# A change to a kernel

A Trainium2 kernel in raw Bass. Each change is traced through the code before it is run; then its result is given, and at the end why.

## The inputs

From the reference program:

~~~python
D_MODEL = 1024
BATCH = 1
SEQ = 512
DEPTH = 1
DEC_BATCH = 8
DEC_SEQ = 1
PAST_LEN = 2048
PAGE_SIZE = 128
HEAD_DIM = 64
GDN_HEADS = 8
FOX_HEADS = 8
GDN_WIDTH = GDN_HEADS * HEAD_DIM
FOX_WIDTH = FOX_HEADS * HEAD_DIM
MIX_WIDTH = GDN_WIDTH + FOX_WIDTH
CONV_WIDTH = 4
GDN_CHUNK = 64
FOX_BLOCK = 128
PROJ_SPLITS = (GDN_WIDTH, GDN_WIDTH, GDN_WIDTH, GDN_WIDTH, GDN_HEADS, GDN_HEADS, FOX_WIDTH, FOX_WIDTH, FOX_WIDTH, FOX_HEADS)
PROJ_WIDTH = 4 * GDN_WIDTH + 2 * GDN_HEADS + 3 * FOX_WIDTH + FOX_HEADS
PEER_HEADS = 8
N_KEYS = 128
N_EXPERTS = N_KEYS * N_KEYS
PEER_TOPK = 16
PEER_DK_HALF = 128
PEER_BLOCK = 256
N_MOD = 6
EPS = 1e-6
kernel_name = 'hymba_gdn_fox_peer_adaln_step'
~~~

The reference program's inputs, by name, type and shape:

~~~text
x_prompt: float32 [1, 512, 1024]
x_sample: float32 [8, 1, 1024]
cache_k: float32 [1, 160, 128, 8, 64]
cache_v: float32 [1, 160, 128, 8, 64]
cache_logf: float32 [1, 160, 128, 8]
state_conv: float32 [1, 8, 3, 1536]
state_delta: float32 [1, 8, 8, 64, 64]
page_table: int32 [8, 16]
c_prompt: float32 [1, 1024]
c_sample: float32 [8, 1024]
w_mod: float32 [1, 1024, 6144]
b_mod: float32 [1, 6144]
w_in: float32 [1, 1024, 3608]
conv_w: float32 [1, 4, 1536]
a_log: float32 [1, 8]
dt_bias: float32 [1, 8]
gdn_norm_w: float32 [1, 64]
fox_fb: float32 [1, 8]
w_out: float32 [1, 1024, 1024]
peer_wq: float32 [1, 1024, 2048]
peer_subkeys: float32 [1, 8, 2, 128, 128]
peer_u: float32 [1, 16384, 1024]
peer_v: float32 [1, 16384, 1024]
final_norm_w: float32 [1024]
~~~

## The kernel

This version passes the check below. Parts that the changes do not touch are left out, as marked.

~~~python
from contextlib import ExitStack
from dataclasses import dataclass
import concourse.bass as bass
from concourse import mybir
F32 = mybir.dt.float32
U32 = mybir.dt.uint32
I32 = mybir.dt.int32
ALU = mybir.AluOpType
ACT = mybir.ActivationFunctionType
AXX = mybir.AxisListType.X
P = 128
D_MODEL, SEQ, NB = 1024, 512, 8
HEADS, HD = 8, 64
WID = HEADS * HD
PAGES = 16
KT = D_MODEL // P
TILES = SEQ // P
TOK = SEQ + NB
CONV = 3 * WID
TAPS = 4
NEXP, NKEY, TOPK, PH = 16384, 128, 16, 8
# ... lines 22 to 27 left out
LATE = 1
# ... lines 29 to 44 left out
def hybrid_decoder_step(nc, a, o):
    ctx = ExitStack()
    with ctx:
        sems = {}
        def S(name):
            if name not in sems:
                sems[name] = ctx.enter_context(nc.semaphore(name))
            return sems[name]
        def sb(name, shape, dt=F32):
            return ctx.enter_context(nc.sbuf_tensor(name, shape, dt))
        def dram(name, shape):
            return nc.dram_tensor(name, shape, F32, kind="Internal").ap()
        ident = sb("ident", [P, P])
# ... lines 58 to 65 left out
        HT = sb("HT", [P, KT, TOK])
        MV = sb("MV", [P, 4, D_MODEL])
        RQ64 = sb("RQ64", [P, 328])
        R1 = sb("R1", [P, 14336])
        R2 = sb("R2", [P, 14700])
        banks = [ctx.enter_context(nc.psum_tensor(f"bank{i}", [P, 512], F32)) for i in range(8)]
        def part(_t, _at, _n, /, **dims):
            v = _t[:, _at:_at + _n]
            if not dims:
                return v
            names = list(dims)
            return v.rearrange(f"row ({' '.join(names)}) -> row {' '.join(names)}", **{k: dims[k] for k in names[1:]})
        GT = part(R1, 0, 6144, t=TILES, c=CONV)
        GZ = [part(R1, 6144 + (t + 3) % TILES * WID, WID) for t in range(TILES)]
# ... lines 80 to 136 left out
        PVA = part(small, 896, 32, b=NB, j=4)
        W = [part(R2, n * 4096, 4096, k=KT, n=512) for n in range(2)]
# ... lines 139 to 145 stand in the diff
        X1 = part(R1, 8320, 2048, n=2, d=D_MODEL)
        LB = [[part(R2, b * 3584 + i * 512, 512, m=4, c=P) for i in range(7)] for b in range(2)]
# ... lines 148 to 155 left out
        def gates_of(i):
            return GZ[i] if i < LATE else LATE_GATES
        H2 = [part(R2, 10240, 1024), MV[:, 3, :]]
        HS2 = part(R2, 12652, 1024)
# ... lines 160 to 168 stand in the diff
        V16 = part(R1, 10880, 32, p=2, n=16)
        I16 = R1[:, 10912:10944].bitcast(U32).rearrange("q (p n) -> q p n", p=2)
        IF = part(R1, 10944, 32, p=2, n=16)
# ... lines 172 to 197 left out
        def h2_rows(t):
            return H2[t % 2] if t < TILES else HS2[0:NB, :]
        def x1_rows(t):
            return X1[:, t % 2, :] if t < TILES else XS1[0:NB, :]
# ... lines 202 to 217 left out
        SS = small[:, 540:560]
# ... lines 219 to 239 left out
        CWN = small[0:48, 896:1024]
# ... lines 241 to 253 left out
        mod_d = dram("mod_d", [9, 6 * D_MODEL])
        scs_d = dram("scs_d", [NB, 2048])
        pick_d = dram("pick_d", [2, NB * PH, TOPK])
        gt_d = dram("gt_d", [TILES, P, CONV])
        gz_d = dram("gz_d", [TILES, P, WID])
        pools = {"A": [0, 1, 2], "V": [3], "D": [4, 5, 6, 7]}
        taken = {"A": 0, "V": 0, "D": 0}
        job_of = {}
        newest = [None]
        last_job = []
        def take_bank(job, pool):
            n = taken[pool]
            taken[pool] += 1
            size = len(pools[pool])
            b = pools[pool][n % size]
            if n >= size:
                nc.tensor.wait_ge(S(f"bank{b}_free"), n // size)
            job_of[job] = (b, n // size + 1)
            newest[0] = job
            return banks[b]
        def full_bank(eng, job):
            b, use = job_of[job]
            eng.wait_ge(S(f"bank{b}_full"), use)
            return banks[b]
        def job_done(eng, job):
            b, use = job_of[job]
            eng.wait_ge(S(f"bank{b}_full"), use)
        def job_read(eng, job):
            b, use = job_of[job]
            eng.wait_ge(S(f"bank{b}_free"), use)
        def full(job):
            return S(f"bank{job_of[job][0]}_full")
        def free(job):
            return S(f"bank{job_of[job][0]}_free")
# ... lines 288 to 298 left out
        before = [next((m for m in range(n - 1, -1, -1) if slot_of[m] == slot_of[n]), None) for n in range(len(chunks))]
# ... lines 300 to 322 left out
            w_parts += [(tile, "wo", c) for c in range(2)] + [(tile, "wq", c) for c in range(4)]
# ... lines 324 to 337 left out
        STEPS = 16
        UNITS = TILES * PH
# ... lines 340 to 364 left out
        def nth_norm(name):
            return 5 + NORMS.index(name)
        def nth_h2(t):
            return 5 + t
        SAMPLES = UNITS
        units = list(range(28)) + [SAMPLES] + list(range(28, UNITS))
        steps_ = [(n, s_) for n in units for s_ in range(NB if n == SAMPLES else STEPS)]
        at_step = {step_: g for g, step_ in enumerate(steps_)}
        AHEAD, BEHIND = 3, 2
        events = range(len(steps_) + BEHIND)
        def step_at(e):
            return steps_[e] if 0 <= e < len(steps_) else (None, None)
# ... lines 377 to 385 left out
        def _(pe):
            def mm(out, lhsT, rhs, start=True, stop=True, sem=None, **k):
                i = nc.tensor.matmul(out, lhsT, rhs, start=start, stop=stop, **k)
                if sem is not None:
                    i.then_inc(sem, 1)
                return i
            def tr(out, in_, sem=None):
                n = in_.shape[0]
                i = nc.tensor.transpose(out, in_, ident[0:n, 0:n])
                if sem is not None:
                    i.then_inc(sem, 1)
# ... lines 397 to 403 left out
            pe.wait_ge(S("silu_c"), 1)
            b = take_bank("cT", "A")
# ... lines 406 to 412 stand in the diff
                b = take_bank(("mod", j), "D")
                for k in range(KT):
# ... lines 415 to 419 left out
            def mod_spread(j):
                pe.wait_ge(S("mod_row"), 4 * j + 4)
                b = take_bank(("mp", j), "A")
                for g in range(4):
                    mm(b[:, g * P:(g + 1) * P], ident[:, 32 * g:32 * g + 1].to_broadcast([P, P]), MR(j), sem=full(("mp", j)) if g == 3 else None)
                b = take_bank(("ms", j), "A")
                for g in range(4):
                    mm(b[0:NB, g * P:(g + 1) * P], ident[:, 32 * g + 1:32 * g + 9], MR(j), sem=full(("ms", j)) if g == 3 else None)
# ... lines 428 to 433 left out
            def first_turn(t):
                n = P if t < 4 else NB
                pe.wait_ge(S("h_ready"), t + 1)
# ... lines 437 to 631 left out
            def decay(i, hb):
                b = take_bank(("dec", i, hb), "D")
                for m, h in enumerate(range(hb, HEADS, 2)):
                    mm(b[:, m * P:(m + 1) * P], G[:, i, h:h + 1].to_broadcast([P, P]), upper[:, :],
                       sem=full(("dec", i, hb)) if m == 3 else None)
# ... lines 637 to 699 left out
            def state_step(i):
                b = take_bank(("dS", i), "D")
                for j in range(4):
                    mm(b[:, j * P:(j + 1) * P], delta(i).kG[:, j * P:(j + 1) * P], delta(i).VN[:, 2 * j:2 * j + 2, :].rearrange("p h d -> p (h d)"),
                       sem=full(("dS", i)) if j == 3 else None)
            def out_turn(i, half):
# ... lines 706 to 710 left out
                job = ("oT", i, half)
# ... lines 712 to 715 left out
            def mix_part(t, c, w, ks, last=None):
                n = P if t < 4 else NB
                job = ("wo", c, t)
# ... lines 719 to 754 left out
            def second_turn(t, half):
# ... lines 756 to 760 left out
                job = ("h2T", t, half)
# ... lines 762 to 764 left out
            def query_part(i, c, j, w, ks):
                n = P if i < TILES - 1 else P + NB
                job = ("qT", i, c, j)
# ... lines 768 to 772 left out
            def scores(i, c):
# ... lines 774 to 776 left out
                for j in range(4):
                    mm(b[:, j * P:(j + 1) * P], QT[:, c * 4 + j, 0:P], KEYT[:, c * 4 + j, :], sem=full(("score", i, c)) if j == 3 else None)
                if i == TILES - 1:
                    b = take_bank(("score", 4, c), "D")
                    for j in range(4):
                        mm(b[0:NB, j * P:(j + 1) * P], QT[:, c * 4 + j, P:P + NB], KEYT[:, c * 4 + j, :], sem=full(("score", 4, c)) if j == 3 else None)
# ... lines 783 to 798 left out
            def head_scores(h):
# ... lines 800 to 802 left out
                for x in range(2):
                    mm(b[:, x * P:(x + 1) * P], QT[:, 2 * h + x, 0:P], KEYT[:, 2 * h + x, :], sem=full(("score", 0, 0, h)) if x else None)
# ... lines 805 to 817 left out
            w = w_slot(pe, 0, "wq", 1)
            for j in range(4):
# ... lines 820 to 827 stand in the diff
                        if j == 4:
                            pe.wait_ge(S("sample_attention"), 1)
                    w = w_slot(pe, i, "wo", c) if q == 0 else W[w_parts.index((i, "wo", c)) % 2]
# ... lines 831 to 862 left out
            def sample_row(t, half):
                b = take_bank(("row", t, half), "D")
                mm(b[:, :], ident[0:NB, t:t + 1].to_broadcast([NB, P]), HS2[0:NB, half * 512:half * 512 + 512], sem=full(("row", t, half)))
# ... lines 866 to 868 left out
            def value_step(g, n, s_):
                t, h = divmod(n, PH)
                k = n * STEPS + s_
# ... lines 872 to 878 stand in the diff
                mm(hi[:, :], DG[:, k % 4, :], UV[g % UN][:, 1536:2048], first, last, S("v_used"))
            def value_pair(g, n, s_):
                t, h = divmod(n, PH)
                k = n * STEPS + s_
# ... lines 883 to 889 stand in the diff
                for bank, at in ((lo, 1024), (hi, 1536)):
                    for b in range(2):
                        mm(bank[64 * b:64 * b + 64, :], DGH[:, (k + b) % 4, :], UV[(g + b) % UN][:, at:at + 512], first, last,
                           S("v_used") if bank is hi else None)
            def sample_step(g, t):
                pe.wait_ge(S("weights"), g + 1)
                if t == 0:
                    take_bank(("ys", 0), "D")
                    take_bank(("ys", 1), "D")
# ... lines 899 to 905 stand in the diff
                if n == SAMPLES:
                    sample_step(g, s_)
                elif n is not None and n >= PAIRED * PH:
# ... lines 909 to 914 stand in the diff
                    sample_row(t, half)
                if step_at(e) == (26, 2):
                    pe.wait_ge(S("picks_in"), 32)
                    b = take_bank("ixT", "D")
                    tr(b[:, 0:8], EISF[0:NB, :])
                    tr(b[:, 8:16], GTS[0:NB, :], full("ixT"))
# ... lines 921 to 927 stand in the diff
            act.wait_ge(S("cT_ready"), 1)
            nc.scalar.sem_inc(free("cT"), 1)
            b = full_bank(act, "cwT")
            A(small[:, 72:120], b[:, 0:48], ACT.Copy).then_inc(free("cwT"), 1)
            def first_root(t):
                n = P if t < 4 else NB
                act.wait_ge(S("sumsq"), t + 1)
                A(SS[0:n, 5 + t:6 + t], SS[0:n, t:t + 1], ACT.Sqrt, scale=1.0 / D_MODEL, bias=EPSB[0:n, :]).then_inc(S("root"), 1)
            def first_turned(t):
                n = P if t < 4 else NB
                for half in range(2):
                    b = full_bank(act, ("hT", t, half))
                    A(HT[:, half * 4:half * 4 + 4, t * P:t * P + n], b[:, 0:4 * n].rearrange("p (k n) -> p k n", k=4),
                      ACT.Copy).then_inc(S("hT_ready"), 1)
                    act.wait_ge(S("hT_ready"), 2 * t + half + 1)
                    act.sem_inc(free(("hT", t, half)), 1)
            first_root(0)
            for j in range(4):
                b = full_bank(act, ("mp", j))
                A(MV[:, j // 2, j % 2 * 512:j % 2 * 512 + 512], b[:, :], ACT.Copy).then_inc(S("mv_in"), 1)
                act.wait_ge(S("mv_in"), 2 * j + 1)
                act.sem_inc(free(("mp", j)), 1)
                b = full_bank(act, ("ms", j))
                A(MV[0:NB, 2 + j // 2, j % 2 * 512:j % 2 * 512 + 512], b[0:NB, :], ACT.Copy).then_inc(S("mv_in"), 1)
                act.wait_ge(S("mv_in"), 2 * j + 2)
                act.sem_inc(free(("ms", j)), 1)
            def sample_rows(job, col, func, scale=1.0):
                b = full_bank(act, job)
                for g in range(4):
                    A(PS[0:NB, col + g * P:col + (g + 1) * P], b[32 * g:32 * g + NB, 0:P], func, scale=scale).then_inc(S("sample_cols"), 1)
                    cols_done[0] += 1
                act.wait_ge(S("sample_cols"), cols_done[0])
                act.sem_inc(free(job), 1)
            cols_done = [0]
            for t in range(5):
                first_turned(t)
                if t < 4:
                    first_root(t + 1)
                    b = full_bank(act, ("fv", t))
                    A(VT[:, t, :], b[:, :], ACT.Copy).then_inc(free(("fv", t)), 1)
            sample_rows(("fq", 4), COL_FQ, ACT.Copy, HD ** -0.5)
            sample_rows(("fv", 4), COL_FV, ACT.Copy)
            for name, dst, scale, col in (("fq", FQ, HD ** -0.5, COL_FQ), ("fk", FK, 1.0, COL_FK)):
                if name == "fk":
                    sample_rows((name, 4), col, ACT.Copy, scale)
                for j in range(4):
                    b = full_bank(act, (name, j))
                    A(dst[:, j, :], b[:, :], ACT.Copy, scale=scale).then_inc(S(name + "_ready"), 1)
                    act.wait_ge(S(name + "_ready"), j + 1)
                    act.sem_inc(free((name, j)), 1)
            for t in range(4):
                b = full_bank(act, ("gz", t))
                A(GZ[t], b[:, :], ACT.Silu).then_inc(free(("gz", t)), 1)
# ... lines 981 to 1070 left out
            def solve_out(i, hb, lv):
# ... lines 1072 to 1074 left out
                A(delta(i).BATCH[hb][0], b[:, :].rearrange("p (m c) -> p m c", m=4), ACT.Copy,
                  scale=1.0 if i < LATE else -1.0).then_inc(free(("T", i, hb, lv)), 1)
            def corrected(i, hb, lv, name):
                b = full_bank(act, (name, i, hb, lv))
                A(delta(i).BATCH[hb][3 if name == "X" else 4], b[:, :].rearrange("p (m c) -> p m c", m=4),
                  ACT.Copy).then_inc(free((name, i, hb, lv)), 1)
            def keys_out(i):
                b = full_bank(act, ("wt", i))
                A(delta(i).WT, b[:, :].rearrange("p (j c) -> p j c", j=4), ACT.Copy).then_inc(free(("wt", i)), 1)
            def values_out(i):
                b = full_bank(act, ("vn", i))
                A(delta(i).VN, b[:, :].rearrange("p (h d) -> p h d", h=8), ACT.Copy).then_inc(free(("vn", i)), 1)
# ... lines 1087 to 1104 left out
            def root(name, t):
                n = P if t < 4 else NB
                act.wait_ge(S("sumsq"), nth_norm(name) + 1)
                A(SS[0:n, 5 + t:6 + t], SS[0:n, t:t + 1], ACT.Sqrt, scale=1.0 / D_MODEL, bias=EPSB[0:n, :]).then_inc(S("root"), 1)
            def second_turned(t, half):
# ... lines 1110 to 1112 left out
                A(HT[:, half * 4:half * 4 + 4, t * P:t * P + n], b[:, 0:4 * n].rearrange("p (k n) -> p k n", k=4),
                  ACT.Copy).then_inc(free(("h2T", t, half)), 1)
            def halves(t):
                low, high = h2_rows(t)[0:64], h2_rows(t)[64:P]
                act.wait_ge(S("h_ready"), nth_h2(t) + 1)
                job_done(act, ("h2T", t, 1))
                if t:
                    act.wait_ge(S("dots"), at_step[t * PH - 1, STEPS - 1] + 1)
                A(H2HIGH[64:P], high, ACT.Copy).then_inc(S("half_rows"), 1)
                A(H2HIGH[0:64], high, ACT.Copy).then_inc(S("half_rows"), 1)
                act.wait_ge(S("half_rows"), 3 * t + 2)
                A(high, low, ACT.Copy).then_inc(S("half_rows"), 1)
            def query_out(i, c, j):
                b = full_bank(act, ("qT", i, c, j))
                if i and j == 0:
                    act.wait_ge(S("picked"), (i - 1) * PH + 2 * c + 2)
                n = P if i < TILES - 1 else P + NB
                A(QT[:, c * 4 + j, 0:n], b[:, 0:n], ACT.Copy).then_inc(free(("qT", i, c, j)), 1)
            def scores_out(i, c):
                b = full_bank(act, ("score", i, c))
# ... lines 1133 to 1142 stand in the diff
                b = full_bank(act, ("key", q))
                A(KEYT[:, q * 4:q * 4 + 4, :], b[:, :].rearrange("p (b n) -> p b n", b=4), ACT.Copy).then_inc(free(("key", q)), 1)
# ... lines 1145 to 1149 left out
            def diagonal(g):
# ... lines 1151 to 1155 left out
                if k >= 4:
                    act.wait_ge(S("v_used"), at_step[divmod(k - 4, STEPS)] + 1)
                dst, ones_ = (DGH, FOLD) if n < PAIRED * PH else (DG, ident[:, :])
                A(dst[:, k % 4, :], ones_, ACT.Copy, scale=AG[:, n % 4, s_:s_ + 1]).then_inc(S("diagonal"), 1)
            def gelu(q):
# ... lines 1161 to 1169 left out
                for x in range(s_, s_ + 2):
                    if n == SAMPLES:
                        A(AM[:, 9 * x:9 * x + 1], DOTS[:, x:x + 1], ACT.Copy, scale=GTT[:, x:x + 1]).then_inc(S("weights"), 1)
                    else:
                        gate = (GATS if n < PAIRED * PH else GAT)[:, n % 4, x:x + 1]
                        A(AG[:, n % 4, x:x + 1], AG[:, n % 4, x:x + 1], ACT.Copy, scale=gate).then_inc(S("weights"), 1)
                diagonal(2 * q)
                diagonal(2 * q + 1)
            def head_scores_out(h):
                b = full_bank(act, ("score", 0, 0, h))
                A(QT[:, 2 * h:2 * h + 2, 0:P], b[:, 0:256].rearrange("p (b n) -> p b n", b=2), ACT.Copy).then_inc(free(("score", 0, 0, h)), 1)
# ... lines 1181 to 1190 left out
            def sample_mix(c):
                b = full_bank(act, ("wo", c, 4))
                for g in range(4):
                    at = c * 512 + g * P
                    A(HS2[0:NB, at:at + P], b[32 * g:32 * g + NB, 0:P], ACT.Copy).then_inc(S("sample_mix"), 1)
                act.wait_ge(S("sample_mix"), 4 * c + 4)
                act.sem_inc(free(("wo", c, 4)), 1)
# ... lines 1198 to 1225 left out
                elif kind == "oT":
                    out_turned(i, 0)
# ... lines 1228 to 1237 stand in the diff
                    gates(n + 1)
                if n is not None and n % PH == 2 and PH < n < SAMPLES and s_ == 9:
                    root(f"f{n // PH - 1}", n // PH - 1)
# ... lines 1241 to 1251 left out
        def _(dve):
            V = nc.vector
            count = [0]
            def step(ins):
                count[0] += 1
                ins.then_inc(S("dve_steps"), 1)
            def settle():
                dve.wait_ge(S("dve_steps"), count[0])
# ... lines 1260 to 1263 left out
            V.tensor_tensor(ident[:, :], E, C, ALU.is_equal).then_inc(S("ident_ready"), 1)
# ... lines 1265 to 1305 left out
                V.tensor_tensor(out, out, sh, ALU.add).then_inc(S("h_ready"), 1)
# ... lines 1307 to 1688 left out
            def state_update(i):
# ... lines 1690 to 1701 left out
                dve.sem_inc(S("state"), 2)
            dve.wait_ge(S("decays"), 3)
            dve.wait_ge(S("values_read"), 16)
            dve.sem_inc(S("sq_free"), 1)
            for i in range(LATE):
# ... lines 1707 to 1711 left out
                for lv in range(7):
# ... lines 1713 to 1721 left out
                    if i == 0:
                        if 2 <= lv <= 4:
                            norm_scale(lv - 1)
                        if 1 <= lv <= 3:
# ... lines 1726 to 1728 left out
                            dve.sem_inc(S("sq_free"), 1)
# ... lines 1730 to 1737 left out
                sample_heads_at(z)
                sample_values_at(z)
# ... lines 1740 to 1745 stand in the diff
                if t == 4:
                    x, h, sh, sc = x.rearrange("p (k c) -> p k c", k=KT), h.rearrange("p (k c) -> p k c", k=KT), SH2S, SC2S
                norm_apply(nth_norm(name), x, h, sh, sc, squares_of(t, n))
            def mix_out(t, c):
                n, g1 = (P, G1) if t < 4 else (NB, G1S)
                cs = slice(c * 512, (c + 1) * 512)
                if c == 0:
                    if t < 4:
                        dve.wait_ge(S(f"x_in{t % 2}"), (48, 32)[t % 2] + 16 * (t // 2 + 1))
# ... lines 1755 to 1761 stand in the diff
                    step(V.tensor_tensor(tmp, tmp, g1[0:n, cs], ALU.mult))
                    settle()
                else:
                    b = full_bank(dve, ("wo", c, t))
                    V.tensor_tensor(tmp, b[0:n, :], g1[0:n, cs], ALU.mult).then_inc(free(("wo", c, t)), 1)
                    job_read(dve, ("wo", c, t))
                step(V.tensor_tensor(x, x, tmp, ALU.add))
                if t == 0:
# ... lines 1770 to 1776 left out
                    else:
                        V.scalar_tensor_tensor(tmp, x, 1.0, x, ALU.mult, ALU.mult, accum_out=SS[:, 0:1]).then_inc(S("sumsq"), 1)
                        dve.wait_ge(S("sumsq"), nth_norm("p0") + 1)
# ... lines 1780 to 1783 left out
            def norm_halves():
                h, r = h2_rows(0), SS[:, 5:6]
                dve.wait_ge(S("root"), nth_norm("p0") + 1)
                step(V.reciprocal(r, r))
                settle()
# ... lines 1789 to 1795 stand in the diff
            dve.wait_ge(S("iota"), 3)
            step(V.tensor_copy(IOTA16, IOTAI))
            step(V.tensor_tensor(FOLD, ident[:, 0:64], ident[:, 64:P], ALU.add))
# ... lines 1799 to 1801 left out
            def picks(n, src, fv, eix, paired=False, split=False):
# ... lines 1803 to 1824 left out
                for rnd in range(2):
# ... lines 1826 to 1831 left out
                    if rnd == 0 and split:
                        yield from experts(rows, n, eix, paired, 0, 8)
                        settle()
                        dve.sem_inc(S("first_picks"), 1)
# ... lines 1836 to 1864 left out
            def prompt_picks(n):
# ... lines 1866 to 1871 left out
                dve.sem_inc(S("picked"), 1)
                yield
            def sample_picks():
# ... lines 1875 to 1878 left out
                dve.sem_inc(S("sample_picks"), 1)
# ... lines 1880 to 1885 left out
            def dot(g):
                n, s_ = steps_[g]
                if n % PH == s_ == 0 and n < UNITS:
                    if n < PAIRED * PH:
                        dve.wait_ge(S("half_rows"), 3 * (n // PH) + 3)
                    else:
                        dve.wait_ge(S("h_ready"), nth_h2(n // PH) + 1)
# ... lines 1893 to 1898 left out
                else:
                    V.scalar_tensor_tensor(u, u, 1.0, H2HIGH if s_ % 2 and n < PAIRED * PH else H2[n // PH % 2], ALU.mult, ALU.mult, accum_out=DOT[:, n % 4, s_:s_ + 1]).then_inc(S("dots"), 1)
            def gate_scale(n):
# ... lines 1902 to 1907 left out
                else:
                    for a_, b in blocks:
                        dst, src_ = slice(64 * a_, 64 * a_ + 64), slice(64 * b, 64 * b + 64)
                        step(V.tensor_scalar(GATS[dst, x, b:16:2], GAT[src_, x, a_:16:2], SUMG[src_, x:x + 1], None, ALU.mult))
# ... lines 1912 to 1923 stand in the diff
                step(V.tensor_tensor(y, y, x1_rows(t), ALU.add))
                settle()
                V.scalar_tensor_tensor(x1_rows(t), y, 1.0, y, ALU.mult, ALU.mult, accum_out=SS[0:n, t:t + 1]).then_inc(S("sumsq"), 1)
            def out_rows(t):
                return H2[t % 2] if t < TILES else HS2[0:NB, :]
            def finish(t):
                n, y = (P if t < 4 else NB), out_rows(t)
# ... lines 1931 to 1937 stand in the diff
                settle()
                V.tensor_scalar(GT64[0:64], GT64[0:64], SUM64[0:64], None, ALU.mult).then_inc(S("sample_picks"), 1)
            def sample_indices():
# ... lines 1941 to 1944 left out
                job_read(dve, "ixT")
# ... lines 1946 to 1962 stand in the diff
                elif kind == "tokens":
# ... lines 1964 to 2023 left out
        def _(pool):
# ... lines 2025 to 2028 left out
            T = nc.gpsimd.tensor_tensor
            n = [0]
            def step(ins):
                n[0] += 1
                ins.then_inc(S("pool_steps"), 1)
                pool.wait_ge(S("pool_steps"), n[0])
# ... lines 2035 to 2076 left out
            def mask(i, hb, lv):
# ... lines 2078 to 2084 left out
                T(M, AT, level[:, lv:lv + 1, :].to_broadcast([P, 4, P]), ALU.mult).then_inc(S(f"level{hb}"), 1)
# ... lines 2086 to 2090 left out
            def gather(g):
# ... lines 2092 to 2098 left out
                if g >= UN:
                    pool.wait_ge(S("v_used"), g - UN + 1)
                idx = IXT[:, s_:s_ + 1] if n == SAMPLES else EIX[:, n % 4, s_:s_ + 1]
                nc.gpsimd.indirect_dma_start(UV[g % UN], None, a["peer_uv"][0], bass.IndirectOffsetOnAxis(ap=idx, axis=0)).then_inc(S(f"uv_in{g % UN}"), 16)
# ... lines 2103 to 2110 left out
        def _(sp):
            def load(dst, src, sem, **k):
                sp.dma_start(dst, src, **k).then_inc(S(sem), 16)
            stored = {}
            def store(dst, src, sem):
                sp.dma_start(dst, src, allow_slow_non_contiguous=src.shape[-1] == 1).then_inc(S(sem), 16)
# ... lines 2117 to 2123 stand in the diff
                    job_done(sp, last_job[before[n]])
                load(slot(name), src, f"ring{slot_of[n]}_loaded")
# ... lines 2126 to 2136 left out
            def x_load(t):
                if t >= 2:
                    sp.wait_ge(S("h_ready"), t - 1)
# ... lines 2140 to 2238 left out
            for sem in ("samp_out", "samples_out"):
                sp.wait_ge(S(sem), stored[sem])
# ... lines 2241 to 2254 left out
            for sem in ("samp_out", "samples_out"):
                sp.wait_ge(S(sem), stored[sem])
            sp.sem_inc(S("psbuf_free"), 1)
# ... lines 2258 to 2264 left out
            def value_pages(n):
# ... lines 2266 to 2275 left out
                if q == 0:
                    if b >= 2:
# ... lines 2278 to 2284 stand in the diff
            for z in range(LEVELS_END):
                if z - 2 in MOD_AT[3:]:
# ... lines 2287 to 2296 left out
                    if max(0, value_turn(n) - (3 if n < 16 else 2)) == z:
                        value_pages(n)
# ... lines 2299 to 2306 stand in the diff
                load(LATE_TOKENS, gt_d[i], "late_in")
                load(LATE_GATES, gz_d[i], "late_in")
# ... lines 2309 to 2311 left out
            def weights_in(m):
                i, name, c = w_parts[m]
                if m >= 2:
                    pi, pname, pc = w_parts[m - 2]
                    job_done(sp, ("qT", pi, pc, 3) if pname == "wq" else ("wo", pc, rows_of(pi)[-1]))
                load(W[m % 2], {"wo": w_out, "wq": wq}[name][:, :, c * 512:(c + 1) * 512], f"w{m % 2}_loaded")
# ... lines 2318 to 2324 stand in the diff
            weights_in(0)
            job_done(sp, ("pt", 7))
            load(KN, a["peer_subkeys"][0].rearrange("h p n c -> n (h p) c"), "keys_in")
            weights_in(1)
# ... lines 2329 to 2336 stand in the diff
            def post_slot(i, kind, c=0, j=0, q=0):
                if kind == "wo" and j == rows_of(i)[-1] and q == 3:
                    weights_in(w_parts.index((i, "wo", c)) + 2)
                elif kind == "wq" and j == 3 and q == 1:
# ... lines 2341 to 2346 stand in the diff
                        weights_in(w_parts.index((i, "wo", c)))
                elif kind == "oT":
                    job_done(sp, ("oT", i, 0))
                    if i + 1 < TILES:
                        late_in(i + 1)
                    else:
                        load(G1S[0:NB], mod_d[1:9, 2 * D_MODEL:3 * D_MODEL], "g1_in")
                        tile_in(4)
                        for x, dst in enumerate((SH2S, SC2S)):
                            load(dst, mod_d[1:9, (3 + x) * D_MODEL:(4 + x) * D_MODEL].rearrange("b (k c) -> b k c", k=KT), "mv2_in")
                        sp.wait_ge(S("state"), 9)
                        for r_ in range(2):
# ... lines 2359 to 2365 stand in the diff
            for n in range(UNITS):
                for s_ in range(STEPS):
                    for slot_ in slots_at.get(n * STEPS + s_, ()):
                        post_slot(*slot_)
                    if n > PH and n % PH == 2 and s_ == 12:
                        tile_out(n // PH - 1)
                        if n // PH + 1 < TILES:
# ... lines 2373 to 2379 stand in the diff
                        sp.wait_ge(S("sample_picks"), 2)
                        store(pick_d[0], EI64[0:64], "picks_out")
                        store(pick_d[1], GT64[0:64], "picks_out")
# ... lines 2383 to 2388 stand in the diff
            sp.wait_ge(S("y_ready"), 5)
            store(o["y_prompt"][0, 3 * P:4 * P, :], H2[1], "y_out")
            for sem, n in stored.items():
                sp.wait_ge(S(sem), n)
# ... lines 2393 to 2415 left out
~~~

## The check

Each version is built for the chip and then run in the instruction-level simulator with its race detector on. The run must end, and the outputs must be finite and agree with the reference within bounds. A version can fail by a data race, a semaphore race, a deadlock, NaN or inf, wrong values, a read of memory that it has not written, or a refusal by the build. The simulator fills memory that was never written with NaN and refuses most reads of bytes that still belong to an earlier tile.

## Change 1, to the kernel above

~~~diff
--- before.py
+++ after.py
@@ -139,7 +139,9 @@
         QT = part(R1, 0, 16 * (P + NB), b=16, t=P + NB)
         KEYT = part(R1, 2176, 2048, b=16, n=P)
         SH2, SC2 = part(R1, 4224, 1024), part(R1, 5248, 1024)
-        SCS = part(R1, 4224, 2048)
+        SCS = HT[0:NB, :, 0:2 * P]
+        ROWS, SHIFT, SCALE, GATE2, GAIN = HT[64:68, :, 0:P], 0, 1, 2, 3
+        GAINS = HT[0:NB, :, 0:P]
         G1 = part(R1, 6272, 1024)
         G1S = part(R1, 7296, 1024)
         G2S = G1S
@@ -160,9 +162,10 @@
         XS1 = part(R2, 13676, 1024)
         KN = part(SLOT2, 0, 2048, b=16, c=P)
         FLAT = RING[:, :, :].rearrange("p s n -> p (s n)")
-        UV = [part(FLAT, i * 2048, 2048) for i in range(6)] + [part(R1, 12288, 2048), part(R2, 8192, 2048)]
+        UV = [part(FLAT, i * 2048, 2048) for i in range(6)] + [part(R1, 12288, 2048), part(R2, 8192, 2048), part(R1, 4224, 2048),
+                                                          MV[:, 0:2, :].rearrange("p n d -> p (n d)")]
         UN = len(UV)
-        G2, H2HIGH, FW = MV[:, 0, :], MV[:, 1, :], MV[:, 2, :]
+        H2HIGH = MV[:, 2, :]
         FOLD = hide_q[:, 0:64]
         SX = part(R1, 10368, 256, p=2, n=P)
         CAND = R1[:, 10624:10880]
@@ -406,7 +409,7 @@
             for k in range(KT):
                 tr(b[:, k * 9:k * 9 + 9], SC9[0:9, k * P:(k + 1) * P], full("cT") if k == KT - 1 else None)
             b = take_bank("cwT", "A")
-            pe.wait_ge(S("conv_w_in"), 16)
+            pe.wait_ge(S("c_in"), 48)
             tr(b[:, 0:48], CWN, full("cwT"))
             def mod_chunk(j):
                 w = ring_ready(pe, f"mod{j}")
@@ -820,8 +823,17 @@
                 query_part(0, 1, j, w, range(KT))
             job_read(pe, ("key", 1))
             scores(0, 1)
+            def spread(job, r):
+                pe.wait_ge(S("rows_in"), 32)
+                for half in range(2):
+                    b = take_bank((*job, half), "D")
+                    for k in range(4):
+                        mm(b[:, k * P:(k + 1) * P], ident[64:68, 64 + r:65 + r].to_broadcast([4, P]), ROWS[:, 4 * half + k, :],
+                           sem=full((*job, half)) if k == 3 else None)
             def post_slot(i, kind, c=0, j=0, q=0):
-                if kind == "wo":
+                if kind == "rest" and c in (0, 1):
+                    spread(("shift" if c else "scale", i), SHIFT if c else SCALE)
+                elif kind == "wo":
                     if c == q == 0:
                         for half in range(2 if j < 4 else 1):
                             job_read(pe, ("oT", j, half))
@@ -872,7 +884,7 @@
                 lo, hi = banks[(t % 2) * 2], banks[(t % 2) * 2 + 1]
                 first, last = h == 0 and s_ == 0, h == PH - 1 and s_ == STEPS - 1
                 if first and t >= 2:
-                    pe.wait_ge(S("sums_taken"), t - 1)
+                    pe.wait_ge(S("sums_taken"), 2 * (t - 1))
                 pe.wait_ge(S(f"uv_in{g % UN}"), 16 * (g // UN + 1))
                 pe.wait_ge(S("diagonal"), k + 1)
                 mm(lo[:, :], DG[:, k % 4, :], UV[g % UN][:, 1024:1536], first, last)
@@ -883,7 +895,7 @@
                 lo, hi = banks[(t % 2) * 2], banks[(t % 2) * 2 + 1]
                 first, last = h == 0 and s_ == 0, h == PH - 1 and s_ == STEPS - 2
                 if first and t >= 2:
-                    pe.wait_ge(S("sums_taken"), t - 1)
+                    pe.wait_ge(S("sums_taken"), 2 * (t - 1))
                 for b in range(2):
                     pe.wait_ge(S(f"uv_in{(g + b) % UN}"), 16 * ((g + b) // UN + 1))
                 pe.wait_ge(S("diagonal"), k + 2)
@@ -899,7 +911,7 @@
                 pe.wait_ge(S(f"uv_in{g % UN}"), 16 * (g // UN + 1))
                 for half in range(2):
                     mm(banks[job_of["ys", half][0]][0:NB, :], AM[:, t * 8:t * 8 + 8], UV[g % UN][:, 1024 + half * 512:1536 + half * 512], t == 0, t == NB - 1,
-                       S("v_used") if half else None)
+                       S("v_used") if half else full(("ys", NB - 1 - t)) if t >= NB - 2 else None)
             for e in events:
                 g = e - BEHIND
                 n, s_ = step_at(g)
@@ -909,6 +921,11 @@
                     value_step(g, n, s_)
                 elif n is not None and g % 2 == 0:
                     value_pair(g, n, s_)
+                m, x = step_at(e)
+                if m is not None and m % PH == 2 and m > PH and x in (5, 10):
+                    spread(("gain" if x == 10 else "gate2", m // PH - 1), GAIN if x == 10 else GATE2)
+                elif m == UNITS - 1 and x in (8, 10):
+                    spread(("gain" if x == 10 else "gate2", TILES - 1), GAIN if x == 10 else GATE2)
                 for slot_ in slots_of(e):
                     post_slot(*slot_)
                 for t, half in rows_at(e):
@@ -921,7 +938,7 @@
         @block.scalar
         def _(act):
             A = nc.scalar.activation
-            act.wait_ge(S("c_in"), 32)
+            act.wait_ge(S("c_in"), 48)
             A(SC9[0:9, :], C9[0:9, :], ACT.Silu).then_inc(S("silu_c"), 1)
             b = full_bank(act, "cT")
             A(small[:, 0:72], b[:, 0:72], ACT.Copy).then_inc(S("cT_ready"), 1)
@@ -1133,10 +1150,10 @@
                 A(QT[:, c * 4:c * 4 + 4, 0:P], b[:, :].rearrange("p (b n) -> p b n", b=4), ACT.Copy).then_inc(free(("score", i, c)), 1)
                 if i == TILES - 1:
                     b = full_bank(act, ("score", 4, c))
-                    A(SCS[0:NB, c * 512:(c + 1) * 512], b[0:NB, :], ACT.Copy).then_inc(free(("score", 4, c)), 1)
+                    A(SCS[:, 2 * c:2 * c + 2, :], b[0:NB, :].rearrange("p (k c) -> p k c", k=2), ACT.Copy).then_inc(free(("score", 4, c)), 1)
             out_turned(0, 0)
             out_turned(4, 0)
-            act.wait_ge(S("spilled"), 16 * (TILES - LATE))
+            act.wait_ge(S("spilled"), 32 * (TILES - LATE))
             act.wait_ge(S("sumsq"), nth_norm("p0") + 1)
             A(SS[:, 5:6], SS[:, 0:1], ACT.Sqrt, scale=1.0 / D_MODEL, bias=SS[:, 11:12]).then_inc(S("root"), 1)
             for q in range(4):
@@ -1228,10 +1245,21 @@
             def sample_row(t, half):
                 b = full_bank(act, ("row", t, half))
                 A(H2B[:, t, half * 512:half * 512 + 512], b[:, :], ACT.Copy).then_inc(free(("row", t, half)), 1)
+            def sums_copied(t):
+                act.wait_ge(S("v_used"), at_step[(t + 1) * PH - 1, STEPS - 1] + 1)
+                for half in range(2):
+                    A(H2[t % 2][:, half * 512:(half + 1) * 512], banks[(t % 2) * 2 + half][:, :], ACT.Copy).then_inc(S("sums_taken"), 1)
             for e in events:
                 n, s_ = step_at(e)
                 if n is not None and n % PH == s_ == 0 and 0 < n < PAIRED * PH:
                     halves(n // PH)
+                if n is not None and n % PH == 2 and PH < n < SAMPLES and s_ == 4:
+                    sums_copied(n // PH - 1)
+                if (n, s_) == (UNITS - 1, 9):
+                    act.wait_ge(S("y_out"), 16 * (TILES - 1))
+                    for half in range(2):
+                        b = full_bank(act, ("gate2", TILES - 1, half))
+                        A(H2[0][:, half * 512:(half + 1) * 512], b[:, :], ACT.Copy).then_inc(free(("gate2", TILES - 1, half)), 1)
                 if e % 2 and n is not None:
                     gelu(e // 2)
                 if n is not None and n + 1 < UNITS and s_ == 6:
@@ -1740,6 +1768,23 @@
             settle()
             job_read(dve, ("pt", 7))
             V.tensor_copy(HT[:, 4:8, SEQ:TOK], PVA.rearrange("p b j -> p j b")).then_inc(S("sample_attention"), 1)
+            def norm_tile(t):
+                x, h, r = x1_rows(t), h2_rows(t), SS[:, 5 + t:6 + t]
+                dve.wait_ge(S("root"), nth_norm(f"p{t}") + 1)
+                step(V.reciprocal(r, r))
+                settle()
+                for c in range(2):
+                    cs = slice(c * 512, (c + 1) * 512)
+                    b = full_bank(dve, ("scale", t, c))
+                    V.scalar_tensor_tensor(h[:, cs], x[:, cs], r, b[:, :], ALU.mult, ALU.mult).then_inc(free(("scale", t, c)), 1)
+                for c in range(2):
+                    cs = slice(c * 512, (c + 1) * 512)
+                    b = full_bank(dve, ("shift", t, c))
+                    job_read(dve, ("scale", t, c))
+                    V.tensor_tensor(h[:, cs], h[:, cs], b[:, :], ALU.add).then_inc(free(("shift", t, c)), 1)
+                for c in range(2):
+                    job_read(dve, ("shift", t, c))
+                dve.sem_inc(S("h_ready"), 1)
             def norm_second(name, t):
                 n = P if t < 4 else NB
                 x, h, sh, sc = x1_rows(t), h2_rows(t), SH2[0:n], SC2[0:n]
@@ -1755,7 +1800,7 @@
                     if t in (2, 3):
                         dve.wait_ge(S("y_out"), 16 * (t - 1))
                     if t == 4:
-                        dve.wait_ge(S("g1_in"), 32)
+                        dve.wait_ge(S("g1_in"), 48)
                 tmp, x = h2_rows(t)[:, cs], x1_rows(t)[:, cs]
                 if t == 4:
                     job_read(dve, ("wo", c, t))
@@ -1789,7 +1834,7 @@
                 for c, sem in enumerate((S("first_half"), S("h_ready"))):
                     cs = slice(c * 512, (c + 1) * 512)
                     V.scalar_tensor_tensor(h[:, cs], h[:, cs], r, SH2[:, cs], ALU.mult, ALU.add).then_inc(sem, 1)
-            dve.wait_ge(S("g1_first"), 16)
+            dve.wait_ge(S("g1_in"), 16)
             mix_out(0, 0)
             mix_out(0, 1)
             norm_halves()
@@ -1912,12 +1957,21 @@
                 settle()
                 dve.sem_inc(S("gates_scaled"), 1)
             def sums_out(t):
-                dve.wait_ge(S("g2_in"), 32)
+                if t < TILES - 1:
+                    dve.wait_ge(S("sums_taken"), 2 * t + 2)
+                    for half in range(2):
+                        b = full_bank(dve, ("gate2", t, half))
+                        y = H2[t % 2][:, half * 512:(half + 1) * 512]
+                        V.tensor_tensor(y, y, b[:, :], ALU.mult).then_inc(free(("gate2", t, half)), 1)
+                    for half in range(2):
+                        job_read(dve, ("gate2", t, half))
+                    return
                 dve.wait_ge(S("v_used"), at_step[(t + 1) * PH - 1, STEPS - 1] + 1)
                 for half in range(2):
-                    step(V.tensor_tensor(H2[t % 2][:, half * 512:(half + 1) * 512], banks[(t % 2) * 2 + half][:, :], G2[:, half * 512:(half + 1) * 512], ALU.mult))
-                settle()
-                dve.sem_inc(S("sums_taken"), 1)
+                    cs = slice(half * 512, (half + 1) * 512)
+                    job_read(dve, ("gate2", t, half))
+                    step(V.tensor_tensor(H2[t % 2][:, cs], banks[(t % 2) * 2 + half][:, :], H2[0][:, cs], ALU.mult))
+                settle()
             def residual(t):
                 n, y = (P if t < 4 else NB), out_rows(t)
                 settle()
@@ -1931,7 +1985,18 @@
                 dve.wait_ge(S("root"), nth_norm(f"f{t}") + 1)
                 step(V.reciprocal(SS[0:n, 5 + t:6 + t], SS[0:n, 5 + t:6 + t]))
                 settle()
-                V.scalar_tensor_tensor(y, y, SS[0:n, 5 + t:6 + t], FW[0:n], ALU.mult, ALU.mult).then_inc(S("y_ready"), 1)
+                if t == 4:
+                    dve.wait_ge(S("rows_in"), 48)
+                    y = y.rearrange("p (k c) -> p k c", k=KT)
+                    V.scalar_tensor_tensor(y, y, SS[0:n, 5 + t:6 + t], GAINS, ALU.mult, ALU.mult).then_inc(S("y_ready"), 1)
+                    return
+                for half in range(2):
+                    b = full_bank(dve, ("gain", t, half))
+                    cs = slice(half * 512, (half + 1) * 512)
+                    V.scalar_tensor_tensor(y[:, cs], y[:, cs], SS[0:n, 5 + t:6 + t], b[:, :], ALU.mult, ALU.mult).then_inc(free(("gain", t, half)), 1)
+                for half in range(2):
+                    job_read(dve, ("gain", t, half))
+                dve.sem_inc(S("y_ready"), 1)
             def sample_gates():
                 dve.wait_ge(S("sample_exp"), 1)
                 step(V.reciprocal(SUM64[0:64], SUM64[0:64]))
@@ -1946,17 +2011,19 @@
                 settle()
                 dve.sem_inc(S("sample_gates"), 1)
             def sample_sums():
-                dve.wait_ge(S("g2_in"), 48)
+                dve.wait_ge(S("g1_in"), 64)
                 dve.wait_ge(S("v_used"), at_step[SAMPLES, NB - 1] + 1)
                 for half in range(2):
                     cs = slice(half * 512, (half + 1) * 512)
-                    step(V.tensor_tensor(HS2[0:NB, cs], banks[job_of["ys", half][0]][0:NB, :], G2S[0:NB, cs], ALU.mult))
+                    V.tensor_tensor(HS2[0:NB, cs], banks[job_of["ys", half][0]][0:NB, :], G2S[0:NB, cs], ALU.mult).then_inc(free(("ys", half)), 1)
+                for half in range(2):
+                    job_read(dve, ("ys", half))
             def post_slot(i, kind, c=0, j=0, q=0):
                 if kind == "wo" and q == 3:
                     mix_out(j, c)
                 elif kind == "rest":
                     if c == 1:
-                        norm_second(f"p{i}", i)
+                        norm_tile(i)
                     elif c == 3 and i == TILES - 1:
                         dve.wait_ge(S("mv2_in"), 64)
                         norm_second("p4", 4)
@@ -2117,7 +2184,7 @@
                 stored[sem] = stored.get(sem, 0) + 16
             load(C9[0:1, :], a["c_prompt"], "c_in")
             load(C9[1:9, :], a["c_sample"], "c_in")
-            load(CWN, a["conv_w"][0].rearrange("j (b c) -> (j b) c", c=P), "conv_w_in")
+            load(CWN, a["conv_w"][0].rearrange("j (b c) -> (j b) c", c=P), "c_in")
             def chunk(n):
                 name, src = chunks[n]
                 if before[n] is not None:
@@ -2278,7 +2345,7 @@
                         job_done(sp, ("pv", b - 2))
                     load(VNEW[:, (b % 2) * 512:(b % 2) * 512 + 512], o["v_sample"][0, b:b + 1, 0].rearrange("b h d -> b (h d)"), f"vnew_in{b % 2}")
             for t in range(LATE, TILES):
-                store(gz_d[t], GZ[t], "gates_out")
+                store(gz_d[t], GZ[t], "spilled")
             def tokens_out(t):
                 sp.wait_ge(S("normed"), t + 1)
                 store(gt_d[t], GT[:, t, :], "spilled")
@@ -2299,8 +2366,8 @@
                 if z == FOX_STEPS:
                     for sem in ("mod_out0", "mod_out1"):
                         sp.wait_ge(S(sem), 256)
-                    sp.wait_ge(S("gates_out"), 16 * (TILES - LATE))
-                    load(G1, mod_d[0:1, 2 * D_MODEL:3 * D_MODEL].to_broadcast([P, D_MODEL]), "g1_first")
+                    sp.wait_ge(S("spilled"), 16 * (TILES - LATE))
+                    load(G1, mod_d[0:1, 2 * D_MODEL:3 * D_MODEL].to_broadcast([P, D_MODEL]), "g1_in")
                 if z in (37, 38):
                     tokens_out(z - 36)
             def late_in(i):
@@ -2318,7 +2385,7 @@
             tokens_out(3)
             job_done(sp, ("vn", 0))
             tile_in(0)
-            sp.wait_ge(S("spilled"), 16 * (TILES - LATE))
+            sp.wait_ge(S("spilled"), 32 * (TILES - LATE))
             for i, dst in enumerate((SH2, SC2)):
                 load(dst, mod_d[0:1, (3 + i) * D_MODEL:(4 + i) * D_MODEL].to_broadcast([P, D_MODEL]), "mv2_in")
             job_done(sp, ("dS", 0))
@@ -2329,8 +2396,6 @@
             sp.wait_ge(S("gdn_out"), 1)
             job_done(sp, ("oT", 3, 1))
             tile_in(1)
-            load(G2, mod_d[0:1, 5 * D_MODEL:6 * D_MODEL].to_broadcast([P, D_MODEL]), "g2_in")
-            load(FW, a["final_norm_w"].rearrange("(o d) -> o d", o=1).to_broadcast([P, D_MODEL]), "g2_in")
             late_in(LATE)
             for m in range(2, 4):
                 weights_in(m)
@@ -2341,6 +2406,10 @@
                     m = w_parts.index((i, "wq", c)) + 2
                     if m < len(w_parts) and (w_parts[m][0] == i or w_parts[m][0] < LATE):
                         weights_in(m)
+                elif kind == "tokens" and i == 1 and c == 0:
+                    job_done(sp, ("qT", 0, 3, 3))
+                    load(ROWS[0:3], mod_d[0:1, 3 * D_MODEL:6 * D_MODEL].rearrange("o (r k c) -> (o r) k c", r=3, k=KT), "rows_in")
+                    load(ROWS[3:4], a["final_norm_w"].rearrange("(o k c) -> o k c", o=1, k=KT), "rows_in")
                 elif kind == "dS":
                     job_done(sp, ("dS", i))
                     for c in range(2):
@@ -2359,7 +2428,7 @@
                             store(o["delta_prompt"][0, 0].rearrange("(j a) d e -> a d j e", a=2)[r_], ST[r_ * HD:r_ * HD + HD, :, r_ * HD:r_ * HD + HD], "results_out")
                 elif kind == "turn" and c == 4 and j == 0:
                     sp.wait_ge(S("h_ready"), nth_h2(4) + 1)
-                    load(G2S[0:NB], mod_d[1:9, 5 * D_MODEL:6 * D_MODEL], "g2_in")
+                    load(G2S[0:NB], mod_d[1:9, 5 * D_MODEL:6 * D_MODEL], "g1_in")
             def tile_out(t):
                 sp.wait_ge(S("y_ready"), t + 1)
                 store(o["y_prompt"][0, t * P:(t + 1) * P, :], H2[t % 2], "y_out")
@@ -2373,7 +2442,7 @@
                             tile_in(n // PH + 1)
                     if n == 22 and s_ == 8:
                         job_read(sp, ("score", 4, 3))
-                        store(scs_d, SCS[0:NB, :], "picks_out")
+                        store(scs_d.rearrange("b (k c) -> b k c", k=KT), SCS, "picks_out")
                         sp.wait_ge(S("picks_out"), 16)
                         load(P64[0:64].rearrange("p a n -> p (a n)"), scs_d.rearrange("b (h x) -> (b h) x", h=PH), "scores_in")
                     if n == 25 and s_ == 10:
@@ -2383,6 +2452,7 @@
                         sp.wait_ge(S("picks_out"), 48)
                         load(EISF[0:NB], pick_d[0].rearrange("(b h) k -> b (h k)", h=PH), "picks_in")
                         load(GTS[0:NB], pick_d[1].rearrange("(b h) k -> b (h k)", h=PH), "picks_in")
+                        load(GAINS, a["final_norm_w"].rearrange("(o k c) -> o k c", o=1, k=KT).to_broadcast([NB, KT, P]), "rows_in")
                     if n == 29 and s_ == 12:
                         sp.wait_ge(S("y_ready"), 4)
                         store(o["y_sample"][:, 0, :], HS2[0:NB, :], "results_out")
~~~

### Trace

1. Hunks in order.
 - SCS moves to `HT[0:NB, :, 0:2 * P]`; ROWS is HT partitions 64-67, cols 0:128; GAINS is HT partitions 0-7, cols 0:128.
 - UV grows from 8 to 10 slots (R1 4224:6272 and MV rows 0-1). G2 and FW vanish; H2HIGH moves to MV row 2.
 - `conv_w_in` folds into `c_in`.
 - PE `spread` puts scale, shift, gate2 and gain into D banks 4-7.
 - `sums_taken` counts 2 per tile, raised by ACT. The ys banks now raise full and free.
 - SCS writes and the store are reshaped.
 - ACT `sums_copied` is added, and a gate2 copy into H2[0] for tile 3.
 - DVE gets `norm_tile`, and new `sums_out`, `finish` and `sample_sums`.
 - `gates_out` folds into `spilled`; `g1_first` and part of `g2_in` fold into `g1_in`. `rows_in` is new.

2. `c_in`: three loads give 48. PE and ACT both wait 48, the full total, so no partial count is trusted.

3. `spilled`: tiles 1, 2, 3 store gates (48), then tokens (48). ACT and SP wait `32 * (TILES - LATE)` = 96, the total. The intermediate SP wait is 48, at `z == FOX_STEPS`. Could a token store fill it early? Tokens go out at z = 37 and 38 and after the loop, and the FOX_STEPS block precedes that test within an iteration. With FOX_STEPS at most 37 only gate stores are outstanding. Its value is not printed, so a small doubt remains. G1 (6272:7296) overlaps the GZ slots of tiles 1-3 (6144:7680), and this wait puts the load behind those stores.

4. `g1_in`: first G1 gives 16, and DVE waits 16. Tile 4's wait rises 32 to 48, the old 32 plus 16. G2S adds 16, and `sample_sums` waits 64. G2S is issued only after `h_ready` for tile 4, later than DVE's wait of 48. The G1S load comes at the oT slot for i = 3, far after `mix_out(0, 0)`. The counts agree.

5. Semaphore names: four go (`conv_w_in`, `gates_out`, `g1_first`, `g2_in`) and three come (`rows_in`, `uv_in8`, `uv_in9`). The total falls by one.

6. ROWS: cols 0:128 of HT hold tile 0's turned h2, and SP waits `job_done(sp, ("qT", 0, 3, 3))`, the last tile-0 query. mod_d was settled by the `mod_out` waits of 256. One load fills partitions 64, 65, 66 with modulation rows 3, 4, 5 (shift, scale, gate) and the other fills 67 with the norm weight. `ident[64:68, 64 + r:65 + r]` is 1 at partition 64+r only. K = 4, both operands start at partition 64, M = 128 and N = 128, which is legal, and no unwritten row enters. Whether wq chunk 3 of tile 0 is loaded before the tokens slot lies in omitted schedule lines.

7. Does scale need +1? `norm_second("p4", 4)` uses SC2S straight from the same mod_d columns, so mod_d already holds it. `norm_tile` computes x*r*scale and then adds shift, with `job_read` of the scale banks between. The final shift reads precede `dve.sem_inc(S("h_ready"), 1)`. The `job_read` of the scale banks is there because the Trainium skill's VectorE page says DRAIN does not protect a same-engine read after write.

8. SCS: each c fills k = 2c and 2c+1 with 256 columns, 8*256 = 2048. The store uses k=8, restoring order. It overlaps HT tiles 0 and 1, whose queries are finished by tile 3. Partitions 0-7 never meet ROWS. GAINS overwrites part of SCS only after SP's `picks_out` wait of 16. `finish(4)` waits `rows_in` 48. PE needs 32, and GAINS is issued far later, at unit 25 or after, when PE has already observed 32.

9. UV[8] reuses SH2/SC2. Their last reader is `norm_halves` for tile 0, since tiles 1-3 now use banks and tile 4 uses SH2S. Gather 8 needs picks, which follow from scores and `h_ready`. UV[9] loses no live data: G2 and H2HIGH both left rows 0-1. Reuse waits `v_used` at g-9; g = 10 waits 1, g = 11 waits 2. A pair increments once per b on hi, after both lo matmuls, so the counts match.

10. `sums_copied(t)` fires at units 10, 18, 26, step 4. For t = 0 it waits for all of unit 7's values, which depend on the dots that read H2[0]; copying over H2[0] is therefore ordered. The two halves raise `sums_taken` to 2, 4, 6. PE's tile 2 waits 2 and tile 3 waits 4; DVE waits 2, 4, 6. The banks are not restarted before being copied.

11. Tile 3: PE spreads gate2 at (31,8). ACT at (31,9) waits `y_out` 48, the three earlier outputs, so the store from H2[0] has read it. At (31,8) PE needs at most values 6 and 7, whose diagonals ACT issued by step 7; no cycle. DVE then does `job_read` on gate2 before reading H2[0], and writes H2[1] with one PSUM input.

12. D banks at the end: could gain of tile 3 wait for ys for ever? Each ys use gets one full (half 0 at t = 6 for ys 1, at t = 7 for ys 0) and one free from `sample_sums`. Nobody reads data on that full; `sample_sums` waits `v_used` for step 7. SP expects `y_ready` 4 in unit 29, which suggests that the sample output precedes (31,10). Rotation counts stay aligned.

13. Regular turns: gate2 at step 5 and gain at step 10 each hold two of four banks. ACT's root is at step 9 and SP stores at step 12. The exact DVE slots and neighbouring D jobs are omitted. `norm_tile` drains scale and shift together, exactly four banks. No printed line shows a fifth job between them.

14. `finish`: both gain halves are freed and awaited before `y_ready`. For the sample, y and GAINS are both [8, 8, 128] at partition 0. The y_ready order stays 1, 2, 3, sample 4, last 5.

15. Weighing: the riskiest new access is the ROWS load into HT, closed by the `("qT", 0, 3, 3)` wait. Next is the tile-3 gate copy over H2[0], closed by `y_out` 48. What remains is a bank-rotation deadlock in unseen slots, or a premature `spilled` 48. No printed line leads to either, so the forecast is that the version passes.

Verdict before the run: it passes the check (chance of passing: 70 in 100).

### Result

The version passed the check. It also gave the right result on a Trainium2 chip.

## Why change 1 passed

A near version deadlocked:

~~~text
DeadlockException: Deadlock detected!
simulate(): machine quiescent with 7 timeline(s) still parked — deadlock:
  Core 0: DVE is stuck at I-15346 (TensorScalarPtr, kernel.py:1996): bank4_full (Sem108) is 113 and must be >= 114. Everything found on this core that adds to it has run; PE I-6483 (Matmult, kernel.py:391) is the last in program order.
  Core 0: PL is stuck at I-21690 (EventSemaphore, just after kernel.py:2169): barrier_Pool_Activation_PE_DVE_SP_gather (Sem96) is 2 and must be >= 4. SP I-21687 (Drain) would add 1, but comes 7 instructions after I-21665, where SP is stuck; 1 more instruction would add to it.
[cut]
~~~

From that version to this one:

~~~diff
--- before.py
+++ after.py
@@ -912,5 +912,5 @@
                 for half in range(2):
                     mm(banks[job_of["ys", half][0]][0:NB, :], AM[:, t * 8:t * 8 + 8], UV[g % UN][:, 1024 + half * 512:1536 + half * 512], t == 0, t == NB - 1,
-                       S("v_used") if half else None)
+                       S("v_used") if half else full(("ys", NB - 1 - t)) if t >= NB - 2 else None)
             for e in events:
                 g = e - BEHIND
~~~

The riskiest place is the shared D rotation. `take_bank` gives each job the use number `n // size + 1`, and `full_bank` waits for `bank{b}_full` to reach it. So every use of a bank that a later job takes again must raise full once and free once, even a use whose reader waits on another semaphore.

The new tile-3 `gate2` and `gain` jobs come after the two `ys` uses. With four D banks, `gate2` takes the other two and `gain` likely returns to the `ys` banks. `sample_sums` reads `ys` after `v_used`, so it never needs full, but the next use counts on it.

The kept line is `full(("ys", NB - 1 - t)) if t >= NB - 2 else None`. At t = 6 it raises full for `ys` 1, at t = 7 for `ys` 0, on half-0 matmuls, since half 1 carries `v_used`.

The near version had `None` there. DVE stuck on a `TensorScalarPtr` with bank4_full at 113, needing 114, and every PE increment had run: one use short. It is the per-half gain multiply in `finish`. The pool engine's barrier wait only follows from that. The rule comes from the code, and the message confirms it.

The trace in hindsight. The forecast was right. Step 12 decided it: it asked whether `gain` of tile 3 could wait for ever on `ys` and counted one full and one free per `ys` use, and that full is exactly what the near version lacked. It did not spell out that the next `full_bank` on that bank consumes the count. Steps 3, 6 and 13 rested on left-out lines: the value of `FOX_STEPS`, the wq load order, and the neighbouring D jobs. Step 11's values "6 and 7" also depend on the unprinted `PAIRED`. The pass settles the step 13 deadlock doubt and shows no race from steps 3 and 6 in the simulator. The correct chip run agrees, though it proves no ordering.

To carry over. When new jobs are added to a rotating PSUM bank pool behind a job that was the last user, check that this older job raises both the full and the free count that the later use numbers assume.
